# A change to a kernel

A Trainium2 kernel in raw Bass. Each change is traced through the code before it is run; then its result is given, and at the end why.

## The inputs

From the reference program:

~~~python
D_MODEL = 1024
BATCH = 1
SEQ = 256
DEPTH = 1
HEAD_DIM = 64
RWKV_HEADS = 8
RWKV_WIDTH = RWKV_HEADS * HEAD_DIM
MOBA_HEADS = 8
MOBA_WIDTH = MOBA_HEADS * HEAD_DIM
DECAY_LORA = 64
AAA_LORA = 64
GATE_LORA = 160
MOBA_BLOCK = 256
MOBA_TOPK = 3
Q_CHUNK = 64
ROT_DIM = HEAD_DIM // 4
ROPE_THETA = 500000.0
D_FF = 2816
CONV_WIDTH = 3
NORM_EPS = 1e-6
GN_EPS = 64e-5
N_BRANCH = 2
RWKV_IN = 3 * RWKV_WIDTH + DECAY_LORA + AAA_LORA + GATE_LORA
MOBA_IN = 3 * MOBA_WIDTH
GATE_IN = N_BRANCH * D_MODEL
IN_COLS = RWKV_IN + MOBA_IN + GATE_IN
DEPTH_2 = 2
CHUNK = 64
Q_BLOCK = 128
N_MIXERS = 2
N_HEADS = 16
D_ATT = N_HEADS * HEAD_DIM
SSM_GROUP = 16
D_SSM = D_MODEL
N_GROUPS = D_SSM // SSM_GROUP
STATE = 64
_FF_RAW = -(-8 * D_MODEL // 3)
D_FF_2 = -(-_FF_RAW // 256) * 256
N_FOX = (DEPTH_2 + 1) // 2
N_S5 = DEPTH_2 // 2
EPS = 1e-6
DT_MIN = 1e-3
DT_MAX = 1e-1
_drawn_inputs = setup_inputs
def setup_inputs(seed=0):
    out = dict(first_inputs(seed))
    for name, value in second_inputs(seed + 1).items():
        if name != "x":
            out[name + "_2"] = value
    return out
def setup_inputs(seed=0):
    import zlib
    import numpy as np
    out = dict(_drawn_inputs(seed))
    spreads = {}
    factors = {'w_decay_up': 5.408,
     'rwkv_ln_g': 5.681,
     'rwkv_ln_b': 4.033,
     'q_norm_g': 8.0,
     'k_norm_g': 8.0,
     'ffn_conv_b': 3.472,
     'fox_q_gain_2': 4.602,
     'fox_k_gain_2': 4.59,
     's5_lam_re_2': 8.0,
     's5_c_re_2': 2.684,
     's5_c_im_2': 2.681,
     'mix_post_gain_2': 2.981,
     'ffn_pre_gain_2': 2.71,
     'ffn_post_gain_2': 3.9}
    for name, (base, spread) in spreads.items():
        noise = np.random.default_rng([zlib.crc32(name.encode()), seed]).standard_normal(out[name].shape)
        drawn = base * np.exp(spread * noise) if base else spread * noise
        out[name] = jnp.asarray(drawn.astype(out[name].dtype))
    for name, factor in factors.items():
        out[name] = (out[name] * factor).astype(out[name].dtype)
    return out
~~~

## The kernel

This version passes the check below. Parts that the changes do not touch are left out, as marked.

~~~python
from contextlib import ExitStack
import numpy as np
import concourse.bass as bass
from concourse import mybir
ALU = mybir.AluOpType
ACT = mybir.ActivationFunctionType
F32 = mybir.dt.float32
F32R = mybir.dt.float32r
BF16 = mybir.dt.bfloat16
I32 = mybir.dt.int32
AX = mybir.AxisListType.X
P = 128
# ... lines 13 to 21 left out
E05 = float(np.exp(np.float32(-0.5)))
# ... lines 23 to 68 left out
    def done(self, sem, *event, by=1):
        n = self.counts[id(sem)] = self.counts.get(id(sem), 0) + by
        assert self.values.get(event, (sem, n)) == (sem, n), event
        self.values[event] = (sem, n)
        return sem
    def also(self, event, same_as):
        self.values[event] = self.values[same_as]
    def at(self, *event):
        return self.values[event]
# ... lines 78 to 81 left out
        self.done, self.also = marks.done, marks.also
    def at(self, *event):
        return None, 0
# ... lines 85 to 89 left out
    def wait_ge(self, sem, value):
        if self.seen.get(id(sem), 0) < value:
            self.eng.wait_ge(sem, value)
            self.seen[id(sem)] = value
# ... lines 94 to 100 left out
        self.name, self.free, self.held = name, (), False
# ... lines 102 to 104 left out
def slab_list():
    slabs = []
    for name, nk, w in stream_plan():
        if name == "sg0":
            slabs += [(f"sg{c}", kp, w) for h_ in range(2) for c in range(2) for kp in (2 * h_, 2 * h_ + 1)]
        elif name != "sg1":
            slabs += [(name, kp, w) for kp in range(nk // 2)]
    return slabs
SLABS = slab_list()
def order_of_work():
    order = []
    def emit(*piece):
        order.append(piece)
    wps = [Bank(("w", i)) for i in range(4)]
    tps = [Bank(("t", i)) for i in range(4)]
    at = {"load": 0, "split": 0, "use": 0, "piece": 0}
# ... lines 121 to 125 left out
    def bank():
        for _ in range(4):
            b = tps.pop(0)
            tps.append(b)
            if not b.held:
                return b
        raise ValueError("no bank")
# ... lines 133 to 145 left out
    def stream(name, nk, acts, after=None, banks=None):
# ... lines 147 to 150 left out
        def use(n, kp, j, sub, done):
            assert SLABS[n][0:2] == (name, kp), (SLABS[n], name, kp)
            k = 2 * kp + sub
            first, last = k == 0, k == nk - 1
# ... lines 155 to 160 left out
        nkp = nk // 2
# ... lines 162 to 217 left out
    def kb_of(ready, kb):
        e = ready[kb // 2] if isinstance(ready, list) else ready
        return (e,) if isinstance(e[0], str) else e
    def to_acts(src, ready, acts, nk, gain=None, k0=0, extra=(), kbs=None):
        for kb in kbs or range(nk // 2):
            b, p, k = bank(), new(), k0 + 2 * kb
            emit("to_acts", p, src, kb, acts.name, acts.k0 + k, gain and (gain[0], gain[1] + k), b.name, b.free,
                 [kb_of(ready[j], kb) for j in range(2)], extra)
# ... lines 226 to 230 left out
    def turnover(ready, gname, g0, early=()):
        kbs = [kb for kb in range(4) if kb not in early]
        def do(j):
            for kb in kbs:
                b, p = bank(), new()
                emit("turn_side", p, j, kb, gname, g0, b.name, b.free, kb_of(ready[j], kb))
# ... lines 237 to 242 left out
        def second():
            do(1)
            start_root(ready)
        norm["tok"] = None
        return lambda: do(0), second
    def flat(ready):
        return tuple(e for part in ready for e in part) if isinstance(ready, list) else (ready,)
    def start_root(ready):
# ... lines 251 to 253 left out
        def root():
            for j in range(2):
                emit("square_sum", r, j, flat(ready[j]) + busy)
# ... lines 257 to 263 left out
        b.free = (("take", name, j),)
# ... lines 265 to 283 left out
            emit("rope_table", i)
            yield
        emit("rope_table", 3)
    def take_heads(kind, i, c, name, dst, banks):
        for j in range(2):
            take(dst, name, j, 512 * c, 512, "Copy", banks[j])
            emit("head_squares", kind, i, c, j, name)
    def heads_T(src, dst, nt_, ready, gain=None, extra=(), kbs=None):
        toks = []
        for kb in kbs or range(nt_ // 2):
            b, p = bank(), new()
            emit("heads_T", p, src, dst, kb, gain, b.name, b.free, [kb_of(ready[j], kb) for j in range(2)], extra)
            b.free = (("heads_T", p),)
            toks.append(("heads_T", p))
        return tuple(toks)
    def attention(kind, nh, qk_t, v_t, step, toks=None):
# ... lines 300 to 309 stand in the diff
                    ob = bank()
                    ob.held = True
                    obfree = ob.free
                emit("values", kind, g, ob.name, obfree, v_t)
                if g % 4 == 3:
                    emit("heads_out", kind, g // 4, ob.name)
                    ob.free = (("heads_out", kind, g // 4),)
                    ob.held = False
                    toks.append(("heads_out", kind, g // 4))
            step()
            if 2 <= h_ <= nh + 1:
                g, b = h_ - 2, bank()
                emit("probs_T", kind, g, b.name, b.free)
                b.free = (("probT", kind, g),)
            step()
        return toks
    for i, name in enumerate(("mq", "mk")):
        banks = whole(stream(name, 8, main))
# ... lines 328 to 339 left out
    banks = whole(stream("mv", 8, main))
# ... lines 341 to 350 left out
        done = ()
# ... lines 352 to 362 left out
    def decay_prep():
        emit("lora_acts", z_parts["wl"])
        for kb in range(2):
            bs = [bank(), bank(), bank()]
            emit("lora_up", kb, [b.name for b in bs], [b.free for b in bs], z_parts["wl"])
            for i, b in enumerate(bs):
# ... lines 369 to 379 left out
        b.free = (("key_sqrt",),)
# ... lines 381 to 428 left out
    qk_t = heads_T("mq", "mqT", 4, [("rotate", 0, j) for j in range(2)])
    fill(2)
    qk_t += heads_T("mk", "mkT", 4, [("rotate", 1, j) for j in range(2)])
    attention("m", 8, qk_t, tuple(("take", "mv", j) for j in range(2)), fill)
# ... lines 433 to 450 left out
        b.free = (("key_tokens", name),)
    for c in range(2):
        for t in range(4):
            bs = [bank(), bank()]
            emit("pair_scores", c, t, [b.name for b in bs], [b.free for b in bs])
            for u in range(2):
                bs[u].free = (("masked", c, t, u),)
# ... lines 458 to 486 left out
        b.free = (("U", c),)
# ... lines 488 to 494 left out
        b.free = (("Y", c),)
# ... lines 496 to 510 left out
        b.free = (("y_centre", kb),)
# ... lines 512 to 516 left out
    b.free = (("y_sqrt",),)
# ... lines 518 to 521 left out
        b.free = (("y_scaled", kb),)
# ... lines 523 to 532 left out
    def residual(stage, names, nk, acts, first, between=None):
# ... lines 534 to 536 left out
        banks = whole(stream(names[0], nk, acts))
# ... lines 538 to 541 left out
        whole(stream(names[1], nk, acts, {(0, TAIL - 1): lambda b_: add(1, 0, b_), (1, 1): lambda b_: first(),
# ... lines 543 to 584 left out
        banks = whole(stream(f"ua{i}", 8, main, {(0, 0): lambda b_, f=second: f()} if i == 0 else None))
        take_group("at0", f"ua{i}", banks, at_free[0])
        banks = whole(stream(f"ub{i}", 8, main))
# ... lines 588 to 590 left out
    banks = whole(stream("ut", 8, main))
# ... lines 592 to 600 left out
    def postnorm(names, nk, acts, then=None, begun=None):
# ... lines 602 to 604 left out
        done = [[(("post", i, c, j),) for c in range(2)] for j in range(2)]
        def take_in(c, j, banks, between=None):
# ... lines 607 to 623 left out
        banks = whole(begun or stream(names[0], nk, acts))
# ... lines 625 to 627 left out
        banks = whole(stream(names[1], nk, acts, {(0, TAIL - 1): half_way}))
# ... lines 629 to 633 left out
    def swiglu(l, second, then=None):
        ffn = Acts(f"f{l + 1}")
        sg_free = [(), ()]
        def groups(i, ready):
            to_acts(f"sg{i % 2}", ready, ffn, 4, k0=4 * i)
# ... lines 639 to 651 left out
        banks = whole(stream(name, 8, main))
# ... lines 653 to 668 left out
        b.free = (("forget_take", 1),)
# ... lines 670 to 673 left out
        b.free = (("forget_in",),)
# ... lines 675 to 695 left out
    b.free = (("forget_q",),)
    qk_t = []
    def fox_norms():
# ... lines 699 to 703 left out
        for j in range(2):
            emit("head_norm", "f", 1, j)
            for kb in (2 * j, 2 * j + 1):
                qk_t.extend(heads_T("fq", "fqT", 8, [("head_norm", "f", 0, j) for j in range(2)], gain="fgq", extra=(("fgq",),), kbs=[kb]))
            yield
        for kb in range(4):
            qk_t.extend(heads_T("fk", "fkT", 8, [("head_norm", "f", 1, j) for j in range(2)], gain="fox_g", kbs=[kb]))
# ... lines 711 to 714 left out
        banks = whole(stream(f"fv{c}", 8, main))
# ... lines 716 to 752 left out
    fox_ready = tuple(qk_t) + (("forget_q",), ("forget_part", 2), ("chead",))
# ... lines 754 to 825 left out
    banks = whole(stream("si0", 8, main, {(0, 2): lambda b_, f=second: f()}))
# ... lines 827 to 830 left out
    def drive(m_):
        bs = [bank() for _ in range(4)]
        emit("drive", m_, [b.name for b in bs], [b.free for b in bs], tuple(u_t[m_]))
        for q in range(4):
            bu[4 * m_ + q] = bs[q]
            bs[q].held = True
# ... lines 837 to 839 left out
        b.free, b.held = (("turn_im", n),), False
# ... lines 841 to 847 left out
        b.free = (("s5_gelu", kb),)
# ... lines 849 to 868 left out
    banks = whole(g)
# ... lines 870 to 925 left out
        b.free = (("glu_y", kb),)
# ... lines 927 to 941 left out
def place(nc, ctx):
    t = Tiles()
    def sb(name, shape, dt=F32, stack=ctx):
        return stack.enter_context(nc.sbuf_tensor(name, shape, dt))
# ... lines 946 to 954 left out
    t.maskb = t.maskw[:, :].bitcast(BF16).rearrange("p (a s) -> p a s", a=3)
    t.eps = sb("eps", [P, 4])
    t.st = sb("st", [P, 64])
    t.nt = sb("nt", [P, 4, 64])
    t.bank = {}
    for kind in "wt":
        for i in range(4):
            t.bank[kind, i] = ctx.enter_context(nc.psum_tensor(f"{kind}ps{i}", [P, 512], F32))
    t.acts = {"a": (a_hi, a_lo)}
    with ExitStack() as s1:
        arena = sb("arena", [P, 101 * 256], F32, s1)
        def view(kb, n):
            at0 = int(round(kb * 256))
            return arena[:, at0:at0 + n]
        def halves(kb, n=1024):
            return view(kb, n).rearrange("p (j c) -> p j c", j=2)
        def quarters(kb, n=1024):
            return view(kb, n).rearrange("p (t s) -> p t s", t=4)
        t.yb, t.gates = halves(0), halves(4, 4096)
        t.mq, t.mk, t.mqT, t.mkT, t.mv = halves(4), halves(8), quarters(12), quarters(16), halves(20)
        t.mprob = [view(24, 384), view(25.5, 384), view(34, 384)]
        t.mprobT = [view(27, 384), view(28.5, 384)]
        t.sq = view(30, 512)
        t.rt = view(32, 512).rearrange("p (a n) -> p a n", a=4)
        t.qkg = sb("qkg", [P, 4, 64], F32, s1)
        t.posi = sb("posi", [P, 2], I32, s1)
        t.rope = sb("rope", [P, 6, 2, 8], F32, s1)
        t.mrs = sb("mrs", [P, 32], F32, s1)
        t.mss = t.st[:, 8:40].rearrange("p (i j h) -> p i j h", i=2, j=2)
        t.mrr = t.mrs[:, :].rearrange("p (i j h) -> p i j h", i=2, j=2)
        t.zr, t.zk, t.zv = (quarters(52 + 4 * i) for i in range(3))
        t.lor = view(64, 768).rearrange("p (t s) -> p t s", t=3)
        t.zt = halves(67)
        t.zb = [view(kb, 514).rearrange("p (k s) -> p k s", k=2) for kb in (71, 73.25)]
        t.AR = view(20, 2048).rearrange("p (t c a s) -> p t c a s", t=4, c=2, a=2)
        t.btl, t.ktl = (view(kb, 1024).rearrange("p (t c s) -> p t c s", t=4, c=2) for kb in (28, 32))
        t.Vt = view(36, 1024).rearrange("p (c n) -> p c n", c=2)
        t.Bt, t.Kt = view(40, 512), view(42, 512)
        t.bon, t.gg = quarters(44), quarters(48)
        t.cs = view(76, 1032).rearrange("p (n s) -> p n s", n=8)
        t.Wp = view(80.25, 1032).rearrange("p (n s) -> p n s", n=8)
        t.Wn = view(84.5, 1024).rearrange("p (n s) -> p n s", n=8)
        t.av, t.kk, t.tm = quarters(88.5), quarters(92.5), quarters(96.5)
        t.wlora = view(36, 1024)
        t.wda, t.wgu = t.wlora[:, 0:512], t.wlora[:, 512:1024]
        t.wg2 = view(40, 512)[0:32, :]
        t.r8 = sb("r8", [8, S], F32, s1)
        t.fac = sb("fac", [P, 2, 4], F32, s1)
        t.mmx, t.mnb = sb("mmx", [P, 3, 2], F32, s1), sb("mnb", [P, 3, 2], F32, s1)
        t.msum = sb("msum", [P, 2, 8], F32, s1)
        t.wp1 = t.Wp[:, :, 1:P + 1].rearrange("p (t c) s -> p t c s", t=4)
        t.wp0 = t.Wp[:, :, 0:P].rearrange("p (t c) s -> p t c s", t=4)
        t.wn = t.Wn[:, :, :].rearrange("p (t c) s -> p t c s", t=4)
        t.Sm = view(52, 4096).rearrange("p (h a s) -> p h a s", h=8, a=4)
        t.Ti, t.TT, t.M1 = (view(kb, 1024).rearrange("p (h s) -> p h s", h=8) for kb in (68, 72, 76))
        t.Ao = [view(kb, 512).rearrange("p (h s) -> p h s", h=4) for kb in (80, 82)]
        t.RU, t.U = view(84, 512), view(86, 512)
        t.S0 = view(88, 256).rearrange("p (t v) -> p t v", t=4)
        t.Y, t.Y2 = quarters(89), quarters(93)
        t.ua = [view(52 + 2 * i, 512) for i in range(4)]
    def hidden(name, stack):
        t.acts[name] = (sb(name + "_hi", [P, 22, S], F32R, stack), sb(name + "_lo", [P, 22, S], F32R, stack))
    with ExitStack() as s3:
        hidden("f0", s3)
        t.at = [sb(f"at{i}", [P, 2, 512], F32, s3) for i in range(2)]
        t.aT = [sb(f"aT{i}", [P, 2, S], F32, s3) for i in range(2)]
        t.cv = [sb(f"cv{i}", [P, 2, S], F32, s3) for i in range(2)]
    t.gain = sb("gain0", [P, D])
    t.sqj = sb("sqj", [P, 512])
    with ExitStack() as s4:
        t.fq, t.fk, t.fv, t.fgt = (sb(name, [P, 2, D], F32, s4) for name in ("fq", "fk", "fv", "fgt"))
        t.wf = sb("wf", [P, 8, 16], F32, s4)
        t.fprob = [sb(f"fprob{i}", [P, 384], F32, s4)[:, :] for i in range(3)]
        t.fprobT = [sb(f"fprobT{i}", [P, 384], F32, s4)[:, :] for i in range(2)]
        t.fc = sb("fc", [16, 4, S], F32, s4)
        t.cqt = sb("cqt", [P, 2, 16], F32, s4)
        t.frs = sb("frs", [P, 2, 16], F32, s4)
        t.fmx, t.fnb = sb("fmx", [P, 3, 2], F32, s4), sb("fnb", [P, 3, 2], F32, s4)
        t.fgq = sb("fgq", [P, 1], F32, s4)
        t.cparts = sb("cparts", [P, S], BF16, s4)
        t.chead = sb("chead", [P, 16], BF16, s4)
        t.cone = sb("cone", [P, 16], F32, s4)
        t.fss, t.frr = sb("fss", [P, 64], F32, s4), sb("frr", [P, 64], F32, s4)
        t.fs4 = t.fss[:, :].rearrange("p (i j h) -> p i j h", i=2, j=2)
        t.fr4 = t.frr[:, :].rearrange("p (i j h) -> p i j h", i=2, j=2)
        t.fqT, t.fkT = sb("fqT", [P, 8, S], F32, s4), sb("fkT", [P, 8, S], F32, s4)
    with ExitStack() as s6:
        rot = sb("rot", [P, 4096], F32, s6)
        t.ct, t.stb = (rot[:, 2048 * i:2048 * i + 2048].rearrange("p (i j) -> p i j", i=32) for i in range(2))
        t.tmp512 = [rot[:, 512 * i:512 * i + 512] for i in range(4)]
        t.tmp1024 = [rot[:, 1024 * i:1024 * i + 1024].rearrange("p (k g) -> p k g", k=8) for i in range(4)]
        t.pr = sb("pr", [P, 16, 32], F32, s6)
        t.bt = [sb(f"bt{i}", [P, 8, 2, P], F32, s6) for i in range(4)]
        rdc = sb("rdc", [P, 1024], F32, s6)
        t.rd = [rdc[:, 512 * i:512 * i + 512] for i in range(2)]
        old = CON_AT["bones"]
        t.cc = [sb("cc0", [P, 32, 2, 16], F32, s6)] + [a.rearrange("p (i r c) -> p i r c", i=32, r=2) for a in (t.con[:, old:old + 1024], rdc[:, :])]
# ... lines 1052 to 1078 left out
def wide(ap, n):
    return ap.unsqueeze(2).to_broadcast([ap.shape[0], ap.shape[1], n])
# ... lines 1081 to 1084 left out
def over4(ap):
    return ap.unsqueeze(1).to_broadcast([P, 4, P])
def s5_unit(t, n):
# ... lines 1088 to 1090 left out
    tt = slice(16 * m_ + q, 16 * m_ + q + 13, 4)
    cosines, sines = (x[:, tt, :].unsqueeze(2).to_broadcast([P, 4, 2, 64]) for x in (t.ct, t.stb))
    return a, b, flat, cosines, sines, tt
def sync_program(eng, nc, t, s, m, A, out, order):
# ... lines 1095 to 1099 left out
    def wait_all(events):
        for e in events:
            sp.wait_ge(*m.at(*e))
# ... lines 1103 to 1109 left out
    def x_load(c):
        cols = slice(c * 512, (c + 1) * 512)
# ... lines 1112 to 1132 left out
    def load_gain(i, free):
        wait_all(free)
        fetch(t.gain[:, :], A["post"][i:i + 1, :].to_broadcast([P, D]), s.gain, "post_gain", i)
# ... lines 1136 to 1145 left out
    def store(c, j, x6):
        wait_all(x6)
        cols = slice(c * 512, (c + 1) * 512)
# ... lines 1149 to 1153 left out
def scalar_program(eng, nc, t, s, m, order):
# ... lines 1155 to 1160 left out
    def wait_all(events):
        for e in events:
            act.wait_ge(*m.at(*e))
# ... lines 1164 to 1171 left out
    def to_acts(p, src, kb, acts, k, gain, b, freed, ready, extra):
# ... lines 1173 to 1182 left out
    def turn_side(p, j, kb, gname, g0, b, freed, ready):
# ... lines 1184 to 1213 left out
        elif c:
            act.wait_ge(*m.at("head_sums", kind, i, 0, 1))
        elif i:
            act.wait_ge(*m.at("head_sums", kind, 0, 1 if kind == "f" else 0, 1))
        activate(scratch, src[:, j, 512 * c:512 * c + 512], ACT.Square).then_inc(m.done(s.act_out, "head_squares", kind, i, c, j), 1)
    @part
    def heads_T(p, src, dst, kb, gain, b, freed, ready, extra):
        d, o3 = t.turned[dst][:, 2 * kb:2 * kb + 2, :], by2(t.bank[b][:, :])
        act.wait_ge(*m.at("turned", p))
        wait_all(extra)
        if dst == "uT":
            act.wait_ge(*m.at("grp", "0dn1", 1))
            activate(d.rearrange("p k (s j) -> p k s j", s=4), o3.rearrange("p k (j s) -> p k s j", s=4), ACT.Copy).then_inc(m.done(s.act_out, "heads_T", p), 1)
        elif gain is None:
            activate(d, o3, ACT.Copy).then_inc(m.done(s.act_out, "heads_T", p), 1)
        else:
# ... lines 1230 to 1236 stand in the diff
        if h_ >= 3:
            act.wait_ge(*m.at("probs_T", kind, h_ - 3))
        activate(prob[:, 0:P], t.bank[b][:, 0:P], ACT.Exp, bias=nb[:, 0:1], accum_out=rs[:, 0:1]).then_inc(m.done(s.act_out, "exp_0", kind, h_), 1)
        activate(prob[:, P:3 * P], t.bank[b][:, P:3 * P], ACT.Exp, bias=nb[:, 1:2], accum_out=rs[:, 1:2]).then_inc(
            m.done(s.act_out, "exp", kind, h_), 1)
    @part
    def z_shift(name, dst, kb, n, rows, mu0, ib, b, freed, zfree):
        act.wait_ge(*m.at("z_T", name, kb))
        act.wait_ge(*m.at("shift_zero", 1))
        wait_all(zfree)
        activate(t.zb[ib][0:rows, 0:n, 1:S + 1], by2(t.bank[b][0:rows, 0:n * S]) if n == 2 else
                 t.bank[b][0:rows, 0:S].rearrange("p (k s) -> p k s", k=1), ACT.Copy).then_inc(m.done(s.act_out, "z_copy", name, kb), 1)
    @part
    def lora_acts(z):
        wait_all(z)
        activate(t.lor[0:64, 0, :], t.lor[0:64, 0, :], ACT.Tanh).then_inc(m.done(s.act_out, "lora_tanh"), 1)
        activate(t.lor[:, 1, :], t.lor[:, 1, :], ACT.Sigmoid).then_inc(m.done(s.act_out, "lora_sig_1"), 1)
        activate(t.lor[0:32, 2, :], t.lor[0:32, 2, :], ACT.Sigmoid).then_inc(m.done(s.act_out, "lora_sig"), 1)
    @part
    def lora_up(kb, banks, freed, z):
        for what, name in enumerate(("decay", "aaa", "gate")):
# ... lines 1258 to 1314 left out
    def y_square(kb):
        k2 = slice(2 * kb, 2 * kb + 2)
# ... lines 1317 to 1391 left out
    def c_compact():
        src = t.bt[1][:, :, :, :].rearrange("p k r g -> p (k r g)").rearrange("p (i r c) -> p i r c", i=32, r=2)
        act.wait_ge(*m.at("cz"))
        for g in range(2):
            rows, cols = slice(64 * g, 64 * g + 64), slice(16 * g, 16 * g + 16)
# ... lines 1397 to 1410 left out
    def c_spread(k):
        act.wait_ge(*m.at("c_power", k))
        act.wait_ge(*m.at("slab", SLABS.index(("0dn1", 5, 512))))
        for g in range(2):
            rows, cols = slice(64 * g, 64 * g + 64), slice(16 * g, 16 * g + 16)
# ... lines 1416 to 1430 left out
    def s5_add(n):
        m4 = t.pr[:, 12, s5_unit(t, n)[5]].unsqueeze(2).unsqueeze(3).to_broadcast([P, 4, 2, 63])
# ... lines 1433 to 1456 left out
def vector_program(eng, nc, t, s, m, order):
# ... lines 1458 to 1464 left out
    def wait_all(events):
        for e in events:
            dve.wait_ge(*m.at(*e))
# ... lines 1468 to 1493 left out
    def to_acts(p, src, kb, acts, k, gain, b, freed, ready, extra):
# ... lines 1495 to 1505 left out
    def turn_side(p, j, kb, gname, g0, b, freed, ready):
        hi, lo = t.acts["a"]
        for sub in range(2):
            k, cols = 2 * kb + sub, slice(j * P, (j + 1) * P)
# ... lines 1510 to 1558 left out
            rsqrt(t.frr[:, :], t.fss[:, :], 64, 1.0 / 64, 1e-6, "head_roots", "f")
    @part
    def head_norm(kind, i, j):
        n = 8 if kind == "m" else 16
        dst = ((t.mq, t.mk) if kind == "m" else (t.fq, t.fk))[i]
        r = (t.mrr if kind == "m" else t.fr4)[:, i, j, :]
        d = heads(dst[:, j, :], n)
        dve.wait_ge(*m.at("head_roots", kind))
        if kind == "f":
            V.tensor_tensor(d, d, wide(r, 64), ALU.mult).then_inc(m.done(s.dve_out, "head_norm", kind, i, j), 1)
            return
        V.tensor_tensor(d, d, wide(r, 64), ALU.mult).then_inc(m.done(s.dve_out, "head_unit", i, j), 1)
        dve.wait_ge(*m.at("q_gain"))
        after_last()
        V.tensor_tensor(d, d, t.qkg[:, i, :].unsqueeze(1).to_broadcast([P, n, 64]), ALU.mult).then_inc(
            m.done(s.dve_out, "head_norm", kind, i, j), 1)
# ... lines 1575 to 1581 stand in the diff
        V.tensor_reduce(mx[:, 0:1], t.bank[b][:, 0:P], AX, ALU.max).then_inc(m.done(s.dve_out, "max_0", kind, h_), 1)
        V.tensor_reduce(mx[:, 1:2], t.bank[b][:, P:3 * P], AX, ALU.max).then_inc(m.done(s.dve_out, "max_1", kind, h_), 1)
        after_last()
        if kind == "f":
            V.tensor_tensor(mx, mx, t.cqt[:, :, h_], ALU.add).then_inc(m.done(s.dve_out, "max_c", h_), 1)
            after_last()
        if h_ >= 3:
            dve.wait_ge(*m.at("probs_T", kind, h_ - 3))
        if kind == "f":
            V.scalar_tensor_tensor(nb, mx, -1.0, t.cqt[:, :, h_], ALU.mult, ALU.add).then_inc(m.done(s.dve_out, "neg_max", kind, h_), 1)
        else:
            V.tensor_scalar(nb, mx, -1.0, None, ALU.mult).then_inc(m.done(s.dve_out, "neg_max", kind, h_), 1)
    @part
    def probs_T(kind, g, b, freed):
        dve.wait_ge(*m.at("probs_T", kind, g))
        if g >= 2:
            dve.wait_ge(*m.at("values", kind, g - 2))
        V.tensor_copy(softmax_tiles(kind)[4][g % 2], t.bank[b][:, 0:3 * P]).then_inc(m.done(s.dve_out, "probT", kind, g), 1)
    @part
    def heads_out(kind, q, ob):
        g = 4 * q + 3
        r4 = softmax_tiles(kind)[2][:, :, g - 3:g + 1]
        dst = t.yb if kind == "m" else t.fq
        dve.wait_ge(*m.at("exp", kind, g))
        V.reciprocal(r4, r4).then_inc(m.done(s.dve_out, "sums_inv", kind, q), 1)
        o4 = t.bank[ob][:, :].rearrange("p (j h d) -> p j h d", j=2, h=4)
        d4 = dst[:, :, (g - 3) * 64:(g + 1) * 64].rearrange("p j (h d) -> p j h d", h=4)
# ... lines 1609 to 1622 left out
    def decay_scan(z):
        wait_all(z)
        V.memset(t.cs[:, :, 0:1], 0.0).then_inc(m.done(s.dve_out, "cs0"), 1)
        one = t.eps[:, 2:3].to_broadcast([P, P])
# ... lines 1627 to 1633 left out
    def decay_exp():
        dve.wait_ge(*m.at("cs", 3, 1))
        V.tensor_tensor(t.Wp[:, :, :], t.cs[:, :, :], t.cs[:, :, 64:65].to_broadcast([P, 8, P + 1]), ALU.subtract).then_inc(
# ... lines 1637 to 1683 left out
    def pair_scores(c, i, banks, freed):
        mask2 = const(t, "mask2", 256).unsqueeze(1).to_broadcast([P, 2, 256])
# ... lines 1686 to 1697 left out
    def inverse_base(c, g):
        if g:
            return
        hs = slice(0, 4)
# ... lines 1702 to 1708 left out
    def level_T(c, l, g, b, freed):
        hs = slice(4 * g, 4 * g + 4)
        dve.wait_ge(*m.at("level_T", c, l, g))
        V.tensor_tensor(t.Ti[:, hs, :], t.Ti[:, hs, :], by4(t.bank[b][:, :]), ALU.add).then_inc(m.done(s.dve_out, "T", c, g, l), 1)
    @part
    def level_TT(c, l, g, b, freed):
        hs = slice(4 * g, 4 * g + 4)
# ... lines 1716 to 1738 left out
    def y_mean(kb, b, freed):
        k2 = slice(2 * kb, 2 * kb + 2)
# ... lines 1741 to 1757 left out
    def y_low(kb):
        hi, lo = t.acts["a"]
        k2 = slice(4 + 2 * kb, 6 + 2 * kb)
# ... lines 1761 to 1804 left out
    def post_times(i, name, c, j, b, after_square):
        cols = slice(c * 512, (c + 1) * 512)
# ... lines 1807 to 1838 left out
    def forget(i, b):
# ... lines 1840 to 1849 left out
        elif i == 4:
            dve.wait_ge(*m.at("log_forget"))
            V.tensor_tensor_scan(f2, t.eps[0:16, 2:3].to_broadcast([16, S]), f0, 0.0, ALU.mult, ALU.add).then_inc(
# ... lines 1853 to 1856 left out
    def forget_part(i):
        dve.wait_ge(*m.at("forget_rest", i - 1))
        dve.wait_ge(*m.at("cparts0"))
        V.tensor_copy(t.cparts[32 * i:32 * i + 16, :], f3).then_inc(m.done(s.dve_out, "forget_part", i), 1)
    @part
    def forget_rest(i):
        dve.wait_ge(*m.at("forget_part", i))
        V.tensor_tensor(f3, f3, t.cparts[32 * i:32 * i + 16, :], ALU.subtract).then_inc(m.done(s.dve_out, "forget_rest", i), 1)
    @part
    def gated_heads(kb, ready):
        dve.wait_ge(*m.at(*ready))
# ... lines 1868 to 1970 left out
    def c_power3():
# ... lines 1972 to 1982 left out
        for g in range(2):
            rows, cols = slice(64 * g, 64 * g + 64), slice(16 * g, 16 * g + 16)
# ... lines 1985 to 2054 left out
def gpsimd_program(eng, nc, t, s, m, order):
# ... lines 2056 to 2061 left out
    def wait_all(events):
        for e in events:
            pool.wait_ge(*m.at(*e))
# ... lines 2065 to 2069 left out
    def rotate(i, j):
        d = heads((t.mq, t.mk)[i][:, j, :], 8)
        x1, x2 = d[:, :, 0:8], d[:, :, 8:16]
        cb = t.rope[:, 4, j, :].unsqueeze(1).to_broadcast([P, 8, 8])
        sb_ = t.rope[:, 3, j, :].unsqueeze(1).to_broadcast([P, 8, 8])
# ... lines 2075 to 2113 left out
    def inverse_base(c, g):
        if g == 0:
            return
        hs = slice(4, 8)
# ... lines 2118 to 2124 left out
    def level_left(c, l, g, b, freed):
        hs = slice(4 * g, 4 * g + 4)
# ... lines 2127 to 2139 left out
    def y_square(kb):
        k2 = slice(2 * kb, 2 * kb + 2)
# ... lines 2142 to 2145 left out
    def fox_start(x2):
        wait_all(x2)
        G.memset(t.cparts[:, :], 0.0).then_inc(m.done(s.pool_out, "cparts0"), 1)
        G.tensor_tensor(t.cone[:, :], t.con[:, 0:16], t.con[:, 32:48], ALU.add).then_inc(m.done(s.pool_out, "cone"), 1)
        pool.wait_ge(*m.at("cone"))
        G.tensor_tensor(t.chead[:, :], t.cone[:, :], t.con[:, 64:80], ALU.add).then_inc(m.done(s.pool_out, "chead"), 1)
    @part
    def c_zero():
        pool.wait_ge(*m.at("slab", SLABS.index(("0dn1", 5, 512))))
        for m_ in range(2):
            for g in range(2):
                rows, cols = slice(64 * g, 64 * g + 64), slice(16 - 16 * g, 32 - 16 * g)
# ... lines 2158 to 2161 left out
    def c_power3():
        pool.wait_ge(*m.at("grp", "0dn1", 1))
        for g in range(2):
            rows, cols = slice(64 * g, 64 * g + 64), slice(16 - 16 * g, 32 - 16 * g)
# ... lines 2166 to 2174 left out
    def s5_angle(g, i):
        c, st = t.ct[:, 8 * g:8 * g + 8, :], t.stb[:, 8 * g:8 * g + 8, :]
        if i == 0:
            pool.wait_ge(*m.at("b_power", 0))
            G.tensor_tensor(st, wide(t.pr[:, 13, 8 * g:8 * g + 8], 64), const(t, "iota", 64).unsqueeze(1).to_broadcast([P, 8, 64]),
# ... lines 2180 to 2184 left out
    def s5_skip():
# ... lines 2186 to 2191 left out
        G.tensor_tensor(t.skip, t.eye4.unsqueeze(1).to_broadcast([P, 8, 32]), wide(vcols(t, "d_skip", 8), 32), ALU.mult).then_inc(
# ... lines 2193 to 2207 left out
def tensor_program(eng, nc, t, s, m, order):
    T = nc.tensor
# ... lines 2210 to 2214 left out
    def wait_all(events):
        for e in events:
            pe.wait_ge(*m.at(*e))
# ... lines 2218 to 2220 left out
    def product(name, n, k, j, b, acts, k0, first, last, done, ready, freed):
# ... lines 2222 to 2226 left out
        pe.wait_ge(*m.at(*ready))
        wait_all(freed)
        T.matmul(o, xh, wh, start=first, stop=False)
        T.matmul(o, xl, wh, start=False, stop=False)
        mm = T.matmul(o, xh, wl, start=False, stop=last)
# ... lines 2232 to 2237 left out
    def turn_pair(p, src, kb, b, freed, ready):
        pe.wait_ge(*m.at("con"))
        wait_all(freed)
        for sub in range(2):
            for j in range(2):
                wait_all(ready[j])
                mm = turn(t.bank[b][:, sub * S + j * P:sub * S + (j + 1) * P], t.src[src][:, j, (2 * kb + sub) * P:(2 * kb + sub + 1) * P])
        mm.then_inc(m.done(s.pe_side, "turned", p), 1)
    @part
    def to_acts(p, src, kb, acts, k, gain, b, freed, ready, extra):
        turn_pair(p, src, kb, b, freed, ready)
    @part
    def heads_T(p, src, dst, kb, gain, b, freed, ready, extra):
        turn_pair(p, src, kb, b, freed, ready)
    @part
    def turn_side(p, j, kb, gname, g0, b, freed, ready):
        wait_all(freed)
        wait_all(ready)
        for sub in range(2):
            k = 2 * kb + sub
# ... lines 2258 to 2277 stand in the diff
        pe.wait_ge(*m.at("exp", kind, g))
        wait_all(freed)
        for i in range(3):
            mm = turn(t.bank[b][:, i * P:(i + 1) * P], prob[:, i * P:(i + 1) * P])
        mm.then_inc(m.done(s.pe_side, "probs_T", kind, g), 1)
    @part
    def values(kind, g, ob, obfree, ready):
        vt, probT = (t.mv, t.mprobT[g % 2]) if kind == "m" else (t.fv, t.fprobT[g % 2])
        o, c = t.bank[ob], (g % 4) * 64
        v0, v1 = (vt[:, kb, g * 64:(g + 1) * 64] for kb in range(2))
        pe.wait_ge(*m.at("probT", kind, g))
        wait_all(ready)
        wait_all(obfree)
        T.matmul(o[:, c:c + 64], probT[:, 0:P], v0, start=True, stop=True)
        T.matmul(o[:, S + c:S + c + 64], probT[:, P:2 * P], v0, start=True, stop=False)
        T.matmul(o[:, S + c:S + c + 64], probT[:, 2 * P:3 * P], v1, start=False, stop=True).then_inc(m.done(s.pe_side, "values", kind, g), 1)
    @part
    def z_shift(name, dst, kb, n, rows, mu0, ib, b, freed, zfree):
        wait_all(freed)
# ... lines 2297 to 2302 left out
        mm.then_inc(m.done(s.pe_side, "z_T", name, kb), 1)
    @part
    def lora_up(kb, banks, freed, z):
# ... lines 2306 to 2308 left out
        for sub in range(2):
            i = 2 * kb + sub
            for what in range(2):
                r = slice(64 * what, 64 * what + 64)
                wait_all(freed[what])
                mm = T.matmul(t.bank[banks[what]][:, sub * S:(sub + 1) * S], t.wda[r, i * P:(i + 1) * P], t.lor[r, 0, :], start=True, stop=True)
                if sub:
                    mm.then_inc(m.done(s.pe_side, "lora_mm", kb, what), 1)
# ... lines 2317 to 2323 left out
        mm.then_inc(m.done(s.pe_side, "lora_mm", kb, 2), 1)
    def head_sums(src, b, *event):
        for i in range(4):
            mm = T.matmul(t.bank[b][0:8, 0:S], const(t, "hsel", 32)[:, 8 * i:8 * i + 8], src[:, i, :], start=(i == 0), stop=(i == 3))
        mm.then_inc(m.done(s.pe_side, *event), 1)
    def head_spread(kb, b, *event):
# ... lines 2330 to 2332 left out
        mm.then_inc(m.done(s.pe_side, *event), 1)
    def per_head_sums(src, kb, b, *event):
        for sub in range(2):
            mm = T.matmul(t.bank[b][:, sub * S:(sub + 1) * S], const(t, "bones", P), src[:, 2 * kb + sub, :], start=True, stop=True)
        mm.then_inc(m.done(s.pe_side, *event), 1)
# ... lines 2338 to 2349 left out
    def v_tokens(c, b, freed, z):
# ... lines 2351 to 2355 left out
        mm.then_inc(m.done(s.pe_side, "tokens", "v_tokens", c), 1)
# ... lines 2357 to 2362 left out
    def key_tokens(name, b, freed):
# ... lines 2364 to 2369 left out
        mm.then_inc(m.done(s.pe_side, "tokens", "key_tokens", name), 1)
    @part
    def pair_scores(c, i, banks, freed):
        pe.wait_ge(*m.at("ar", 3))
        pe.wait_ge(*m.at("ktl", 3))
        for n_, keys in enumerate((t.btl, t.ktl)):
            for u in range(2):
                wait_all(freed[u])
                r = slice(64 * u, 64 * u + 64)
                mm = T.matmul(t.bank[banks[u]][:, 256 * n_:256 * n_ + 256], keys[r, i, c, :],
                              t.AR[r, i, c, :, :].rearrange("p a s -> p (a s)"), start=True, stop=True)
                if n_:
                    mm.then_inc(m.done(s.pe_side, "pair", c, i, u), 1)
    @part
    def inverse_turn(c, g, b, freed):
# ... lines 2385 to 2388 left out
        mm.then_inc(m.done(s.pe_side, "inverse_turn", c, g), 1)
    @part
    def level_left(c, l, g, b, freed):
# ... lines 2392 to 2396 left out
        mm.then_inc(m.done(s.pe_side, "left", c, l, g), 1)
    @part
    def level_T(c, l, g, b, freed):
# ... lines 2400 to 2404 left out
        mm.then_inc(m.done(s.pe_side, "level_T", c, l, g), 1)
    @part
    def level_TT(c, l, g, b, freed):
# ... lines 2408 to 2412 left out
        mm.then_inc(m.done(s.pe_side, "level_TT", c, l, g), 1)
    @part
    def right_side(c, par, b, freed):
# ... lines 2416 to 2420 left out
        r = slice(64 * par, 64 * par + 64)
# ... lines 2422 to 2427 left out
        mm.then_inc(m.done(s.pe_side, "right", c, par), 1)
    @part
    def solve(c, b, freed):
# ... lines 2431 to 2437 left out
        mm.then_inc(m.done(s.pe_side, "solve", c), 1)
    @part
    def carry(b, freed):
# ... lines 2441 to 2444 left out
        for hh in range(8):
            p0, i, hd = 64 * (hh % 2), hh // 2, slice(hh * 64, hh * 64 + 64)
            o = t.bank[b][p0:p0 + 64, i * 64:(i + 1) * 64]
            T.matmul(o, t.Bt[:, hd], t.U[:, hd], start=True, stop=False)
            mm = T.matmul(o, t.Kt[:, hd], t.Vt[:, 0, hd], start=False, stop=True)
        mm.then_inc(m.done(s.pe_side, "carry"), 1)
    @part
    def rwkv_out(c, b, freed):
        wait_all(freed)
        pe.wait_ge(*m.at("U", c))
        for hh in range(8):
            p0, i, hd = 64 * (hh % 2), hh // 2, slice(hh * 64, hh * 64 + 64)
            o = t.bank[b][p0:p0 + 64, i * P:(i + 1) * P]
            T.matmul(o, t.Vt[:, c, hd], t.Sm[:, hh, 3, :], start=True, stop=False)
            if c:
                T.matmul(o, t.S0[p0:p0 + 64, i, :], t.AR[p0:p0 + 64, i, 1, 1, :], start=False, stop=False)
            mm = T.matmul(o, t.U[:, hd], t.Sm[:, hh, 1, :], start=False, stop=True)
        mm.then_inc(m.done(s.pe_side, "rwkv_y", c), 1)
# ... lines 2463 to 2480 left out
    def conv_T(i, u, which, dst, name, c0, b, freed):
# ... lines 2482 to 2487 left out
        mm.then_inc(m.done(s.pe_side, "conv_T", i, u, which), 1)
    @part
    def forget_mm(b, freed, ready):
        wait_all(freed)
        wait_all(ready)
# ... lines 2493 to 2498 left out
        mm.then_inc(m.done(s.pe_side, "forget_mm"), 1)
    @part
    def forget_T(b, freed):
# ... lines 2502 to 2505 left out
        mm.then_inc(m.done(s.pe_side, "forget_T"), 1)
    @part
    def forget_q(b, freed):
# ... lines 2509 to 2512 left out
        mm.then_inc(m.done(s.pe_side, "forget_qT"), 1)
    @part
    def a_rows(i, b, freed):
# ... lines 2516 to 2518 left out
        for kt in (2 * i, 2 * i + 1):
            for r in range(2):
                for q in range(4):
                    tile = 4 * kt + q
                    mm = T.matmul(t.bank[b][32 * q:32 * q + 32, 256 * (kt % 2) + P * r:256 * (kt % 2) + P * r + P],
                                  t.pr[:, 4 + r, tile:tile + 1].to_broadcast([P, 32]), t.con[:, 0:P], start=True, stop=True, tile_position=(0, 32 * q))
        mm.then_inc(m.done(s.pe_side, "a_rows_mm", i), 1)
    @part
    def b_turn(p, b, freed):
# ... lines 2528 to 2532 left out
        mm.then_inc(m.done(s.pe_side, "b_turn", p), 1)
    @part
    def k_build(p, b, freed):
# ... lines 2536 to 2545 left out
        mm.then_inc(m.done(s.pe_side, "k_build", p), 1)
    @part
    def drive(m_, banks, freed, u_t):
# ... lines 2549 to 2552 left out
        for k4 in range(4):
            kt = 4 * m_ + k4
            for r in range(2):
                for step in range(4):
                    for q in range(4):
                        rows = slice(32 * q, 32 * q + 32)
                        mm = T.matmul(t.bank[banks[q]][:, 128 * k4 + 64 * r:128 * k4 + 64 * r + 64], t.bt[step][rows, kt, r, :],
                                      t.uT[rows, kt, 64 * step:64 * step + 64], start=(step == 0), stop=(step == 3), tile_position=(32 * q, 0))
        mm.then_inc(m.done(s.pe_side, "drive", m_), 1)
    def y_part(banks, kt, c0, n):
        at0 = 256 * (kt % 2) + c0
        return t.bank[banks[kt % 4 // 2]], slice(at0, at0 + n)
    @part
    def s5_near(m_, banks, freed):
# ... lines 2567 to 2569 left out
        for kt in range(4 * m_, 4 * m_ + 4):
            for lag in range(4):
                w, c0, u0, n = (t.near[m_][:, kt % 4, lag, :], 64 * lag, 0, 192 - 64 * lag) if lag < 3 else (t.skip[:, kt, :], 192, 192, 64)
                b, cols = y_part(banks, kt, c0, n)
                for q in range(4):
                    rows = slice(32 * q, 32 * q + 32)
                    T.matmul(b[rows, cols], w[rows, :], t.uT[rows, kt, u0:u0 + n], start=(kt % 2 == 0 and lag == 0), stop=False, tile_position=(32 * q, 32 * q))
    @part
    def s5_far(m_, banks):
# ... lines 2579 to 2582 left out
        for kt in range(4 * m_, 4 * m_ + 4):
# ... lines 2584 to 2591 left out
            if kt % 2:
                mm.then_inc(m.done(s.pe_side, "s5_y", kt // 2), 1)
    @part
    def glu(kb, b, freed):
# ... lines 2596 to 2600 left out
        mm.then_inc(m.done(s.pe_side, "glu_T", kb), 1)
# ... lines 2602 to 2604 left out
class Signals:
    def __init__(self, make):
        self.pe_sums, self.pe_side = make("pe_sums"), make("pe_side")
# ... lines 2608 to 2644 left out
def constants():
# ... lines 2646 to 2667 left out
    return con, (words.view(np.uint32) >> 16).astype(np.uint16).view(np.int16)
def arrays_of(inputs):
# ... lines 2670 to 2741 left out
    for name, nk, w in stream_plan():
        a = src[name]
        assert a.shape == (nk * P, w), (name, a.shape)
        out["w_" + name] = a.reshape(nk // 2, 2, P, w).transpose(0, 2, 1, 3).reshape(nk // 2, P, 2 * w)
# ... lines 2746 to 2756 left out
~~~

## The check

Each version is built for the chip and then run in the instruction-level simulator with its race detector on. The run must end, and the outputs must be finite and agree with the reference within bounds. A version can fail by a data race, a semaphore race, a deadlock, NaN or inf, wrong values, a read of memory that it has not written, or a refusal by the build. The simulator fills memory that was never written with NaN and refuses most reads of bytes that still belong to an earlier tile.

## Change 1, to the kernel above

~~~diff
--- before.py
+++ after.py
@@ -300,10 +300,13 @@
         ob = None
         toks = [] if toks is None else toks
         for h_ in range(nh + 3):
+            if h_ < nh and h_ % 2 == 0:
+                bs = [bank(), bank()]
+                emit("scores", kind, h_ // 2, [b.name for b in bs], [b.free for b in bs], qk_t)
+                for u in range(2):
+                    bs[u].free = (("exp", kind, h_ + u),)
             if h_ < nh:
-                b = bank()
-                emit("scores", kind, h_, b.name, b.free, qk_t)
-                b.free = (("exp", kind, h_),)
+                emit("scored", kind, h_, bs[h_ % 2].name)
             g = h_ - 3
             if g >= 0:
                 if g % 4 == 0:
@@ -1230,7 +1233,7 @@
             g = t.fgq[:, 0:1] if gain == "fgq" else vcol(t, "fox_g", 1)
             activate(d, o3, ACT.Copy, scale=g).then_inc(m.done(s.act_out, "heads_T", p), 1)
     @part
-    def scores(kind, h_, b, freed, ready):
+    def scored(kind, h_, b):
         nb, rs, prob = (t.mnb, t.msum, t.mprob[h_ % 3]) if kind == "m" else (t.fnb, t.frs, t.fprob[h_ % 3])
         nb, rs = nb[:, h_ % 3, :], rs[:, :, h_]
         act.wait_ge(*m.at("neg_max", kind, h_))
@@ -1575,7 +1578,7 @@
     def softmax_tiles(kind):
         return (t.mmx, t.mnb, t.msum, t.mprob, t.mprobT) if kind == "m" else (t.fmx, t.fnb, t.frs, t.fprob, t.fprobT)
     @part
-    def scores(kind, h_, b, freed, ready):
+    def scored(kind, h_, b):
         mx, nb, _, _, _ = softmax_tiles(kind)
         mx, nb = mx[:, h_ % 3, :], nb[:, h_ % 3, :]
         dve.wait_ge(*m.at("scores", kind, h_))
@@ -2258,20 +2261,24 @@
             mm = turn(t.bank[b][:, sub * P:(sub + 1) * P], t.x[:, j, k * P:(k + 1) * P])
         mm.then_inc(m.done(s.pe_side, "turned", p), 1)
     @part
-    def scores(kind, h_, b, freed, ready):
+    def scores(kind, i, banks, freed, ready):
         qT, kT = (t.mqT, t.mkT) if kind == "m" else (t.fqT, t.fkT)
-        p0, i = 64 * (h_ % 2), h_ // 2
         wait_all(ready)
-        wait_all(freed)
         pe.wait_ge(*m.at("tab"))
         for j in range(2):
-            nk = P * (j + 1)
-            o = t.bank[b][:, 0:P] if j == 0 else t.bank[b][:, P:3 * P]
-            T.matmul(o, qT[p0:p0 + 64, i, j * P:(j + 1) * P], kT[p0:p0 + 64, i, 0:nk], start=True, stop=False)
+            for u in range(2):
+                wait_all(freed[u])
+                r, nk = slice(64 * u, 64 * u + 64), P * (j + 1)
+                T.matmul(t.bank[banks[u]][:, P * j:P * j + nk], qT[r, i, j * P:(j + 1) * P], kT[r, i, 0:nk], start=j == 0, stop=False)
+        for u in range(2):
+            o, h_ = t.bank[banks[u]], 2 * i + u
             if kind == "f":
-                T.matmul(o, t.chead[0:96, h_:h_ + 1].to_broadcast([96, P]), t.cparts[0:96, 0:nk], start=False, stop=False)
-            mm = T.matmul(o, t.maskb[:, 0, :], t.maskb[:, 2 - j:3, :].rearrange("p a s -> p (a s)"), start=False, stop=True)
-        mm.then_inc(m.done(s.pe_side, "scores", kind, h_), 1)
+                for j in range(2):
+                    nk = P * (j + 1)
+                    T.matmul(o[:, P * j:P * j + nk], t.chead[0:96, h_:h_ + 1].to_broadcast([96, P]), t.cparts[0:96, 0:nk], start=False, stop=False)
+            T.matmul(o[:, 0:P], t.maskb[:, 0, :], t.maskb[:, 2, :], start=False, stop=False)
+            T.matmul(o[:, 2 * P:3 * P], t.maskb[:, 0, :], t.maskb[:, 2, :], start=False, stop=True).then_inc(
+                m.done(s.pe_side, "scores", kind, h_), 1)
     @part
     def probs_T(kind, g, b, freed):
         prob = (t.mprob if kind == "m" else t.fprob)[g % 3]
~~~

### Trace

1. Hunks in order.
   - `attention`: at even `h_`, two banks are drawn with `bs = [bank(), bank()]`. One `scores` piece carries both and sets `free` to `exp h_` and `exp h_+1`. Each head then gets a `scored` piece.
   - ACT: `scores` becomes `scored(kind, h_, b)`; its body is unchanged.
   - DVE: the same rename.
   - PE: `scores` handles heads 2i and 2i+1 in two PSUM banks. Start flags, matmul order and mask columns change; the semaphore is still `s.pe_side`, with one increment per head.

2. Dispatch of the names. PE keeps `scores`; ACT and DVE now have only `scored`. Does an engine tolerate a piece it has no part for? `c_zero` is shown only on GpSimd, while `values` is shown only on PE, and both come from the same order. So a missing part is skipped. The arguments match: `emit("scored", kind, h_, bs[h_ % 2].name)` against `(kind, h_, b)`, and five arguments for PE's `scores`. At `h_=1`, `bs` still holds the pair drawn at 0, and head 1 reads `bs[1]`, which PE fills at u=1.

3. Loop ends. nh=8: pairs are drawn at 0, 2, 4, 6, giving i=0..3; heads 2i+u cover 0..7. nh=16: i=0..7, heads 0..15. `mqT` has four tiles and `fqT` eight, so `qT[r, i, ...]` is in range. For `h_ >= nh` no `scores` or `scored` is emitted. No gap.

4. PSUM flags in one bank, u=0. j=0 writes columns 0:128 with `start=True`; M is 128, so the written bits of all four quadrants in that bank are cleared and those of columns 0:128 set. j=1 writes `P * j:P * j + nk` = 128:384 with `start=False`. Does it add to old data? The Trainium skill's PSUM page states that a matmul without the first flag overwrites where the bit is clear, and the j=0 matmul cleared the whole bank. It overwrites. The u=1 `start=True` between them is in another bank, so it clears nothing here. The j=1 matmul no longer clears the j=0 bits, which is needed because j=0's mask is now added later.

5. Forget bias, kind "f". Both j add `chead` times `cparts` to 0:128 and 128:384, the columns whose bits are set. K is 96 on both operands and the output is 128 rows by nk columns. The head index is `h_ = 2 * i + u`. The values match the old ones.

6. Mask. Formerly j=0 added slot 2 to 0:128, and j=1 added slots 1 and 2 to 128:384. Now slot 2 goes to 0:128 and to 256:384; slot 1 is dropped from 128:256. Is slot 1 zero? The constants are left out. Columns 128:256 are queries 128..255 against keys 0..127, all in the past, and `probs_T` and `values` use all three tiles, so a causal additive mask there must be zero. The new columns are right on that reading. `t.maskb[:, 2, :]` is [128,128], the same form as slot 0.

7. Stop flags. Columns 0:128 never see `stop=True`. The skill's PSUM page says the last flag has no effect on hardware and acts as 0x0. `s5_near` also leaves stop off in matmuls whose banks are finished by others. The increment sits on the last matmul of each head, and matmuls complete in program order, so `scores h` means every write to that bank is done.

8. Row tiles. u=0 reads partitions 0..63 and u=1 reads 64..127, adjacent in the queue and able to overlap. Different row tiles of one tiling mode may not write one bank and quadrant at once: these write `banks[0]` and `banks[1]`, two distinct banks since two consecutive `bank()` calls cannot return the same one with at least three unheld. Within a bank, the 64-row tile is followed by the 96- or 128-row products, which share its rows. DVE reads bank u=0 while PE finishes bank u=1: different banks, no collision.

9. Bank reuse. `wait_all(freed[u])` stands before the first write to each bank. Rotation without step work, banks 0..3: h=0 takes 0,1; h=2 takes 2,3, then `probs_T 0` takes 0 (free at exp 0); h=3 holds 1 (exp 1), `probs_T 1` takes 2 (exp 2). h=4 takes 3 (exp 3) and 0 (probT 0); `probs_T 2` skips held 1 and takes 2. h=5: `probs_T 3` takes 3 (exp 4). h=6 takes 0 (exp 5) and 2 (probT 2); `heads_out 0` then frees 1; `probs_T 4` takes 3. h=7 holds 0 (exp 6), and `probs_T 5` takes 1. Every awaited event belongs to an earlier piece.

10. Cycle check of the softmax chain. PE at pair h=4 waits exp 3. ACT's exp 3 waits `neg_max 3` and `probs_T 0`; the latter is issued on PE at h=2. DVE's head 3 waits the same. At h=5 ACT waits `probs_T 2`, issued on PE at h=4 and itself waiting exp 2. All backward in order. The prob, nb and mx slots modulo 3 keep their former guards, since `scored` stands where `scores` did.

11. Step work. `step()` runs twice between the pair at even h and `scored h+1`. Can it draw the second bank early? That bank is marked free at `exp h+1`, a piece later in the order. A piece drawing it would make PE wait on ACT's later exp while ACT first waits for that piece: a cycle. With one bank held, the draws after the pair run third bank (`probs_T`), first bank, second bank. Two extra draws in that window would therefore deadlock; with none held, four draws in all. At h=0 no `probs_T` is emitted, so four step draws would be needed.

12. What the steps draw. `fill` and fox's step generator are left out. Products take the separate "w" banks (`wps`), so a stream alone draws none of these. `z_shift` does have a bank with a `freed` argument, and may be fed by `fill`; two of them inside one even-h window with a held bank would be needed. For kind "m" an even pair with a hold at the time occurs at h=4, and at h=6 until `heads_out 0`. The printed lines show no such pair of draws, but they do not exclude it either.

13. Data readiness. `wait_all(ready)` precedes all reads, and `ready` carries every `heads_T` token, with `forget_part 2` and `chead` for fox. Head 2i+1 is computed earlier than before, but the tokens cover all heads. `tab` guards the mask as before. No added SBUF.

14. Weighing. Flags, columns, banks and waits agree. The riskiest new access is the j=1 write with `start=False`, closed by the j=0 `start=j == 0` clearing the whole bank. The remaining risk is the deadlock of step 11, dependent on unprinted step work. The forecast is a pass.

Verdict before the run: it passes the check (chance of passing: 71 in 100).

### Result

The version deadlocked.

~~~text
DeadlockException: Deadlock detected!
simulate(): machine quiescent with 5 timeline(s) still parked — deadlock:
  Core 0: PE waits for ACT, ACT waits for DVE, DVE waits for PE.
  Core 0: PE is stuck at I-5591 (EventSemaphore, just before kernel.py:2339): act_out (Sem103) is 68 and must be >= 70. ACT I-914 (Activation, kernel.py:1242) would add 1, but comes 2 instructions after I-913, where ACT is stuck; 416 more instructions would add to it.
  Core 0: ACT is stuck at I-913 (EventSemaphore, just before kernel.py:1242): dve_out (Sem105) is 100 and must be >= 105. DVE I-2670 (TensorTensor, kernel.py:1656) would add 1, but comes 1 instruction after I-2669, where DVE is stuck; 874 more instructions would add to it.
  Core 0: DVE is stuck at I-2669 (EventSemaphore, just before kernel.py:1656): pe_side (Sem101) is 30 and must be >= 31. PE I-5593 (Matmult, kernel.py:2339) would add 1, but comes 2 instructions after I-5591, where PE is stuck; 303 more instructions would add to it.
  Core 0: SP is stuck at I-125 (DMACopy, kernel.py:1107): pe_sums (Sem100) is 32 and must be >= 33. PE I-5612 (Matmult, kernel.py:2234) would add 1, but comes 19 instructions after I-5591, where PE is stuck; 361 more instructions would add to it.
  Core 0: PL is stuck at I-4946 (EventSemaphore, just before kernel.py:2109): dve_out (Sem105) is 100 and must be >= 102. DVE I-2670 (TensorTensor, kernel.py:1656) would add 1, but comes 1 instruction after I-2669, where DVE is stuck; 874 more instructions would add to it.
~~~

## Trying a fix

Step 11 found it. PE at I-5591, before the product of `head_spread`, waits for `act_out` 70, the second head's `exp`. ACT I-913 needs `neg_max` (`dve_out` 105), and DVE I-2669 needs `pe_side` 31 from PE I-5593. `scored h+1` must precede the steps.

~~~diff
--- before.py
+++ after.py
@@ -300,4 +300,8 @@
         ob = None
         toks = [] if toks is None else toks
+        def turn_probs(g):
+            b = bank()
+            emit("probs_T", kind, g, b.name, b.free)
+            b.free = (("probT", kind, g),)
         for h_ in range(nh + 3):
             if h_ < nh and h_ % 2 == 0:
@@ -306,6 +310,9 @@
                 for u in range(2):
                     bs[u].free = (("exp", kind, h_ + u),)
-            if h_ < nh:
-                emit("scored", kind, h_, bs[h_ % 2].name)
+                emit("scored", kind, h_, bs[0].name)
+            if h_ % 2 == 0 and 2 <= h_ <= nh + 1:
+                turn_probs(h_ - 2)
+            if h_ < nh and h_ % 2 == 0:
+                emit("scored", kind, h_ + 1, bs[1].name)
             g = h_ - 3
             if g >= 0:
@@ -321,8 +328,6 @@
                     toks.append(("heads_out", kind, g // 4))
             step()
-            if 2 <= h_ <= nh + 1:
-                g, b = h_ - 2, bank()
-                emit("probs_T", kind, g, b.name, b.free)
-                b.free = (("probT", kind, g),)
+            if h_ % 2 and 2 <= h_ <= nh + 1:
+                turn_probs(h_ - 2)
             step()
         return toks
~~~

Both `scored` pieces now precede every step, so a step that draws either bank waits only backward. `probs_T h-2` moves between them because head h+1 reuses its slot modulo 3; it draws a third bank while at most one is held, and its `values h-4` wait is older. Risks are a bank held by unprinted work, and the dropped slot 1 mask or the missing stop, which the deadlock may have hidden. The odds favour a pass. Chance of passing: 83 in 100.

The patched version passed the check.

The run confirms that emitting both `scored` pieces before the steps removes the cycle, and that the mask and stop flags pass; it does not isolate the `probs_T` move, and the patched version was not run on a chip. The patch cures the fault and keeps the pairing, but PE's `probs_T` now precedes `values` and a step at even `h_`. "`scored h+1` must precede the steps" is too strong: holding its bank would also break this cycle. Placing the product in `head_spread`, and "at most one is held", rest on left-out lines.

## Why change 1 failed

The deciding rule comes from the code: each engine runs its pieces in the one emitted order, so a piece that draws a bank and waits for an event of a later piece closes a cycle where the engines that give the event must first get past work that needs the drawing piece. In the original kernel one `scores` piece served PE, DVE and ACT, so the exp always came first. A chip would hang too; the Trainium skill's hang page lists unsatisfiable waits as a cause.

The trace in hindsight. Step 11 had the mechanism. Step 12 let it go with "The printed lines show no such pair of draws" and considered `z_shift` alone beside the streams.

The printed code holds other work that draws these banks. `decay_prep`, defined before `attention("m", ..., fill)`, draws `bs = [bank(), bank(), bank()]` for each `kb`, and a `key_sqrt` event frees another bank. Step 12 was also wrong that a held bank "would be needed": by step 11's own count, with none held at h=2, `probs_T` and three step draws reach the odd head's bank, and one `kb` of `decay_prep` draws three. What `fill` runs is not printed, but safety should not have rested on its draw count: nothing printed limits it, while the old placement needed no limit, and neither does that of the patched version.

Step 9's "Every awaited event belongs to an earlier piece" holds only without step work, as its rotation assumes, and step 10's "All backward in order" left out the waits inside step pieces. The words "waits agree" and the forecast in step 14 are therefore false.

To carry over. When a change marks a rotating bank or other slot free at an event, check that the piece producing the event is emitted before any piece that can draw the slot next, including pieces from a callback such as `step()`. Where it is not, check that nothing the event needs waits for the drawing piece.
